# A change to a kernel

A Trainium2 kernel in raw Bass. Each change is traced through the code before it is run; then its result is given, and at the end why.

## The inputs

From the reference program:

~~~python
D_MODEL = 1024
BATCH = 1
SEQ = 512
DEPTH = 1
D_FF = 2816
ROPE_THETA = 10000.0
NORM_EPS = 1e-6
Q_BLOCK = 128
H_A = 8
Q_LORA = 384
KV_LORA = 256
D_NOPE = 64
D_ROPE_A = 32
D_V_A = 64
H_IDX = 8
D_IDX = 32
TOPK_MAX = 256
DIL_PAIRS = ((128, 1), (512, 4), (2048, 16))
N_GROUPS_B = 3
H_B = 4
D_HEAD_B = 64
N_MOD = 9
COLS = (Q_LORA, KV_LORA, D_ROPE_A, D_IDX, H_IDX, 3 * N_GROUPS_B * H_B * D_HEAD_B, 2 * D_MODEL)
D_IN = sum(COLS)
WIDTH_A = H_A * D_V_A
WIDTH_B = H_B * D_HEAD_B
D_MIX = D_MODEL
EPS = 1e-6
MLA_HEADS = 8
MLA_QK_NOPE = 64
MLA_QK_ROPE = 32
MLA_QK_DIM = MLA_QK_NOPE + MLA_QK_ROPE
MLA_V_DIM = 64
MLA_Q_RANK = 256
MLA_KV_RANK = 128
MLA_WIDTH = MLA_HEADS * MLA_V_DIM
ATTN_BLOCK = 128
RET_HEADS = 8
RET_HEAD_DIM = 64
RET_WIDTH = RET_HEADS * RET_HEAD_DIM
RET_CHUNK = 128
IN_SPLITS = (
    MLA_Q_RANK,
    MLA_KV_RANK,
    MLA_QK_ROPE,
    RET_WIDTH, RET_WIDTH, RET_WIDTH, RET_WIDTH,
)
IN_COLS = sum(IN_SPLITS)
PEER_HEADS = 8
PEER_N_KEYS = 128
def setup_inputs(seed=0):
    out = dict(first_inputs(seed))
    for name, value in second_inputs(seed + 1).items():
        if name != "x":
            out[name + "_2"] = value
    return out
def setup_inputs(seed=0):
    import zlib
    import numpy as np
    out = dict(_drawn_inputs(seed))
    spreads = {}
    factors = {'g_pre_ffn2': 2.712,
     'g_post_ffn2': 3.287,
     'g_q_norm_2': 8.0,
     'g_kv_norm_2': 5.061,
     'g_ret_norm_2': 18.271,
     'g_final_2': 7.821,
     'g_norm2_2': 5.245}
    for name, (base, spread) in spreads.items():
        noise = np.random.default_rng([zlib.crc32(name.encode()), seed]).standard_normal(out[name].shape)
        drawn = base * np.exp(spread * noise) if base else spread * noise
        out[name] = __import__('jax').numpy.asarray(drawn.astype(out[name].dtype))
    for name, factor in factors.items():
        out[name] = (out[name] * factor).astype(out[name].dtype)
    return out
~~~

## The kernel

This version passes the check below. Parts that the changes do not touch are left out, as marked.

~~~python
from contextlib import ExitStack
import numpy as np
import concourse.bass as bass
from concourse import mybir
F32 = mybir.dt.float32
F32R = mybir.dt.float32r
I32 = mybir.dt.int32
U32 = mybir.dt.uint32
ALU = mybir.AluOpType
ACT = mybir.ActivationFunctionType
AX = mybir.AxisListType
P = 128
# ... lines 13 to 57 left out
        at = sum(x.shape[1] for x in parts)
# ... lines 59 to 95 left out
        self.eng, self.sem, self.n = eng, sem, 0
# ... lines 97 to 103 left out
class Bufs:
    def __init__(self, nc):
        self.nc, self.sems = nc, []
    def sem(self, name):
        self.sems.append(self.nc.alloc_semaphore(name))
        return self.sems[-1]
    def split_pair(self, own, name, chunks):
        return [own.enter_context(self.nc.sbuf_tensor(f"{name}_{part}", [P, chunks, S], F32R)) for part in ("hi", "lo")]
# ... lines 112 to 124 left out
class WeightStream:
# ... lines 126 to 128 left out
        self.before, self.dmas_before = 0, 0
# ... lines 130 to 138 left out
        for at, k, src in srcs:
            w = src.shape[-1]
            sp.dma_start(self.raw[:, j, at:at + k * w].rearrange("p (k n) -> p k n", k=k), src).then_inc(self.arrived[j], 16)
    def round(self, act, n, j, dmas, width=SLOT, first=False):
# ... lines 143 to 145 left out
        self.nc.scalar.activation(self.hi[:, j, 0:width], self.raw[:, j, 0:width], ACT.Copy).then_inc(self.hi_done, 1)
    def rest(self, dve, n, j, width=SLOT):
        dve.wait_ge(self.hi_done, n + 1)
        self.nc.vector.tensor_tensor(self.lo[:, j, 0:width], self.raw[:, j, 0:width], self.hi[:, j, 0:width],
# ... lines 150 to 239 left out
MOD_W = 512
# ... lines 241 to 244 left out
def add_chunk(nc, b, dve, w, acc, c_at, part, before, terms=DC):
# ... lines 246 to 263 left out
    src, at = (d["w_mod"], n) if n < EARLY_1 else (d["w_ada_2"], n - EARLY_1)
# ... lines 265 to 311 left out
class LateModulation:
    def __init__(self, nc, b, d):
        self.nc, self.b = nc, b
        self.rows = [d[name].rearrange("a (k p) n -> p (a k) n", p=P) for name in ("w_mod", "w_ada_2")]
        flat = b.rows[:, :, :].rearrange("p a n -> p (a n)").rearrange("p (k n) -> p k n", n=MOD_W)
        self.w = [[flat[:, 0:4, :], flat[:, 4:8, :]], [flat[:, 8:12, :], b.feat[:, 4:8, :]]]
# ... lines 318 to 322 left out
    def load(self, sp, block, c, j, at, first=False):
# ... lines 324 to 336 left out
    def keep(self, dve, first, last):
        b = self.b
        dve.wait_ge(self.summed, last)
        for block, lo, hi, at in ((0, 0, LATE_1, EARLY_1 * MOD_COLS),
                                  (1, LATE_1, LATE_1 + LATE_2, NMOD1 + EARLY_2 * MOD_COLS)):
            c0, c1 = max(first, lo), min(last, hi)
# ... lines 343 to 346 left out
def stage_modulation_end(nc, b, late):
    N = LATE_1 + LATE_2
    with ExitStack() as own:
# ... lines 350 to 355 left out
        with nc.Block() as block:
# ... lines 357 to 390 left out
            def _(act):
                for n in range(12):
                    act.wait_ge(row_up, n + 1)
                    nc.scalar.activation(b.rows[:, n // 2, (n % 2) * 512:(n % 2) * 512 + 512], b.ps[:, 1 + n % 2, :],
                                         ACT.Copy).then_inc(row_out, 1)
def stage_norm_turn(nc, b, tag, scale_at, shift_at, h_hi, h_lo, lead=None, keep_tokens=None, prefetch=None, post_row=None, queries=None):
# ... lines 397 to 415 left out
    with nc.Block() as block:
# ... lines 417 to 435 left out
        def _(act):
# ... lines 437 to 454 left out
            if queries:
                act.wait_ge(queries_in, 16)
                for n in range(2):
                    nc.scalar.activation(u_hi[:, n, :, :], raw[:, n, :, :], ACT.Copy).then_inc(queries_hi, 1)
            for k in range(0, DC, 2):
# ... lines 460 to 464 left out
                nc.scalar.activation(h_hi[:, k, :], b.feat[:, k, :], ACT.Copy).then_inc(hi_done, 1)
                act.wait_ge(moved_act, k // 2 + 1)
                nc.scalar.activation(h_hi[:, k + 1, :], b.feat[:, k + 1, :], ACT.Copy).then_inc(hi_done, 1)
            if keep_tokens is not None:
                for n in range(2):
                    act.wait_ge(back, n + 1)
                    nc.scalar.activation(keep_tokens[:, n * 512:n * 512 + 512], b.ps[:, n, :], ACT.Copy)
# ... lines 472 to 540 left out
def stage_split(nc, b, tag, jobs, ws, next_jobs):
    hi_done = b.sem(f"{tag}_hi_done")
    chunks = [(src[:, k, :], hi[:, k, :], lo[:, k, :]) for src, hi, lo in jobs for k in range(src.shape[1])]
    with nc.Block() as block:
# ... lines 545 to 549 left out
        def _(act):
            for src, hi, _lo in chunks:
                nc.scalar.activation(hi, src, ACT.Copy).then_inc(hi_done, 1)
# ... lines 553 to 561 left out
def gate_up_slot(ws, sp, n, j, wg, wu, at, first=False):
    cols = bass.ds(at, P)
    ws.load(sp, n, j, [(0, DC, wg[:, :, cols]), (DC * P, DC, wu[:, :, cols])], first)
def stage_swiglu(nc, b, tag, wg, wu, w_down, h_hi, h_lo, ws, late=None):
# ... lines 566 to 572 left out
    with ExitStack() as own:
# ... lines 574 to 589 left out
        with nc.Block() as block:
# ... lines 591 to 617 left out
            def _(act):
                for part in range(2):
# ... lines 620 to 622 left out
                    def chunk(i, j, prepare=True, first=False):
# ... lines 624 to 634 left out
                        nc.scalar.activation(gu_hi[:, i * 2 + j, :], gu[:, j, :], ACT.Copy).then_inc(gu_hi_done, 1)
# ... lines 636 to 649 left out
            def _(dve):
                for part in range(2):
                    base, c0, n = slots[part], firsts[part], counts[part]
                    def chunk(i, j, first=False, last=False):
# ... lines 654 to 663 left out
                        if late:
                            if last:
# ... lines 666 to 674 left out
                    chunk(n // 2 - 1, 1, last=True)
# ... lines 676 to 770 left out
def stage_project(nc, b, tag, jobs, weights, ropes=(), copies=(), beside=None):
    slots, w, w_in = 2, weights.w, weights.w_in
    with ExitStack() as own:
# ... lines 774 to 794 left out
        with nc.Block() as block:
# ... lines 796 to 801 left out
            def _(pe):
                for n, (src, nk, lhsT, _s) in enumerate(jobs):
                    width = src.shape[-1]
                    pe.wait_ge(w_in[n % slots], 16 * (n // slots + 1))
                    for i in range(TT):
# ... lines 807 to 809 left out
                        for k in range(nk):
                            ins = mm(nc, b.ps[:, bank, 0:width], lhsT(k, i), w[:, n % slots, k, 0:width],
# ... lines 812 to 814 left out
            def _(act):
                for n, (src, _n, _l, stores) in enumerate(jobs):
                    for i in acts:
                        act.wait_ge(up, n * TT + i + 1)
                        for dst, ps in stores(i, b.ps[:, (n % 2) * TT + i, 0:src.shape[-1]]):
                            ins = nc.scalar.activation(dst, ps, ACT.Copy)
# ... lines 821 to 868 left out
def stage_project_split(nc, b, tag, jobs, ws, add_row=None, ropes=(), norms=(), norms_after=0, multiplied_slots=0):
    HALF = DC // 2
    with ExitStack() as own:
# ... lines 872 to 882 left out
        width = [job[0].shape[-1] for job in jobs]
# ... lines 884 to 930 left out
        def evacuate(eng, n, mine, copy, out):
            for i in mine:
                wait_up(eng, n, i)
                for dst, ps in jobs[n][2](i, b.ps[:, (n % 2) * TT + i, 0:width[n]]):
                    ins = copy(dst, ps)
                ins.then_inc(out, 1)
        with nc.Block() as block:
# ... lines 938 to 942 left out
            def _(act):
                for m in range(n_slots + 2):
                    if first <= m < n_slots:
                        job_round(ws, act, jobs, m)
                    if m >= 2 and m % 2 == 0 and add_row is None:
                        evacuate(act, m // 2 - 1, (0, 2), lambda dst, ps: nc.scalar.activation(dst, ps, ACT.Copy), out_act)
# ... lines 949 to 962 left out
                        if q < len(ropes) and ropes[q][0] <= m // 2 - 1:
                            rope(dve, q)
                            q += 1
                    if norms and m == 2 * norms_after + 4:
                        norm_scale(dve)
                assert q == len(ropes)
            if add_row is not None:
                @block.gpsimd
                def _(pool):
                    for n in range(len(jobs)):
                        at = slice(n * 512, (n + 1) * 512)
                        for i in range(TT):
                            pool.wait_ge(out_dve, n * TT + i + 1)
                            nc.gpsimd.tensor_tensor(b.x[:, i, at], b.x[:, i, at], b.tok[:, i, at], ALU.add)
            @block.tensor
            def _(pe):
                for m in range(multiplied_slots, n_slots):
                    n, half = m // 2, m % 2
                    w = width[n]
                    pe.wait_ge(ws.lo_done, ws.before + m + 1)
                    for i in range(TT):
                        if half == 0 and n >= 2:
                            pe.wait_ge(out_act if i % 2 == 0 else out_dve, (n - 2) * 2 + i // 2 + 1)
                        for k in range(HALF):
                            ins = split_products(nc, b.ps[:, (n % 2) * TT + i, 0:w], jobs[n][1](half * HALF + k, i),
                                                 ws.parts(m % 2, k * w, w), half == 0 and k == 0,
                                                 half == 1 and k == HALF - 1)
                        if i == TT - 1:
                            ins.then_inc(ws.used, 1)
                        elif half:
                            ins.then_inc(up, 1)
def stage_turn(nc, b, tag, jobs, prefetch=None):
    NB = 8
    turned = b.sem(f"{tag}_turned")
    out_act = b.sem(f"{tag}_out_act")
    out_dve = b.sem(f"{tag}_out_dve")
    with nc.Block() as block:
        if prefetch:
            @block.sync
            def _(sp):
                prefetch(sp)
        @block.tensor
        def _(pe):
            ident = b.const("identity")
            for n, (src, f, _d, _s) in enumerate(jobs):
                if n >= NB:
                    pe.wait_ge(out_act if n % 2 == 0 else out_dve, (n - NB) // 2 + 1)
                for i in range(TT):
                    ins = nc.tensor.transpose(b.ps[0:f, n % NB, i * P:(i + 1) * P], src(i), ident)
                ins.then_inc(turned, 1)
        @block.scalar
        def _(act):
            for n, (_src, f, dst, scale) in enumerate(jobs):
                if n % 2 == 0:
                    act.wait_ge(turned, n + 1)
                    nc.scalar.activation(dst, b.ps[0:f, n % NB, :], ACT.Copy,
                                         scale=1.0 if scale is None else scale).then_inc(out_act, 1)
        @block.vector
        def _(dve):
            for n, (_src, f, dst, scale) in enumerate(jobs):
                if n % 2:
                    dve.wait_ge(turned, n + 1)
                    if scale is None:
                        ins = nc.vector.tensor_copy(dst, b.ps[0:f, n % NB, :])
                    else:
                        ins = nc.vector.tensor_scalar(dst, b.ps[0:f, n % NB, :], scale, None, ALU.mult)
                    ins.then_inc(out_dve, 1)
def stage_attention_pairs(nc, b, tag, items, width, scale, bias_in=None, beside=None):
    N = len(items)
    NP = N // 2
    with ExitStack() as own:
        neg = own.enter_context(nc.sbuf_tensor(f"{tag}_neg", [P, 2, width], F32))
        prob = own.enter_context(nc.sbuf_tensor(f"{tag}_prob", [P, 4, width], F32))
        prob_t = own.enter_context(nc.sbuf_tensor(f"{tag}_prob_t", [P, 4, width], F32))
        neg_max = own.enter_context(nc.sbuf_tensor(f"{tag}_neg_max", [P, N], F32))
        total = own.enter_context(nc.sbuf_tensor(f"{tag}_total", [P, N], F32))
        inverse = own.enter_context(nc.sbuf_tensor(f"{tag}_inverse", [P, N], F32))
        scores_up = b.sem(f"{tag}_pair_scores_up")
        biased = b.sem(f"{tag}_biased")
        exp_done = b.sem(f"{tag}_exp_done")
# ... lines 1043 to 1055 stand in the diff
            at = DV * (n % 2)
            return b.ps[at:at + DV, 6 + n % 2, 0:P]
        with nc.Block() as block:
            @block.tensor
            def _(pe):
                ident = b.const("identity")
                def scores(p):
                    if p >= 1:
                        pe.wait_ge(biased, 2 * p)
                    for one, two in zip(items[2 * p][0], items[2 * p + 1][0]):
                        for n, (col, cols, lhsT, rhs) in ((2 * p, one), (2 * p + 1, two)):
                            ins = mm(nc, score_ps(n)[:, col:col + cols], lhsT, rhs, True, True)
# ... lines 1068 to 1080 stand in the diff
                        for n in (2 * p, 2 * p + 1):
                            ins = mm(nc, value_ps(n), items[n][2][k], prob_t[:, n % 4, k * P:(k + 1) * P], k == 0,
                                     k == size[n] // P - 1)
                    ins.then_inc(values_up, 1)
                for p in range(NP + 2):
                    if p < NP:
                        scores(p)
                    if 0 <= p - 1 < NP:
                        turn(2 * p - 2)
                    if p >= 2:
                        values(p - 2)
                    if 0 <= p - 1 < NP:
                        turn(2 * p - 1)
            @block.vector
            def _(dve):
                if bias_in:
                    dve.wait_ge(bias_in, 16)
                for p in range(NP + 1):
                    for n in (2 * p, 2 * p + 1):
                        if p < NP:
                            dve.wait_ge(scores_up, p + 1)
                            if n >= 2:
                                dve.wait_ge(exp_done, n - 1)
                            nc.vector.tensor_tensor_reduce(neg[:, n % 2, 0:size[n]], score_ps(n), items[n][1], -scale, 3e38,
                                                           ALU.add, ALU.min, neg_max[:, n:n + 1]).then_inc(biased, 1)
                    if p >= 1:
                        n = 2 * p - 2
# ... lines 1108 to 1114 stand in the diff
                            nc.vector.reciprocal(inverse[:, n:n + 1], total[:, n:n + 1]).then_inc(inverted, 1)
                    if beside and p < NP:
                        beside(dve, p)
            @block.gpsimd
            def _(pool):
                for n in range(N):
                    pool.wait_ge(inverted, n + 1)
                    nc.gpsimd.tensor_scalar(prob[:, n % 4, 0:size[n]], prob[:, n % 4, 0:size[n]], inverse[:, n:n + 1], None,
                                            ALU.mult).then_inc(scaled, 1)
            @block.scalar
            def _(act):
                for p in range(NP + 2):
                    for n in (2 * p, 2 * p + 1):
                        if p < NP:
                            act.wait_ge(biased, n + 1)
                            if n >= 4:
                                act.wait_ge(prob_up, n - 3)
                            nc.scalar.activation(prob[:, n % 4, 0:size[n]], neg[:, n % 2, 0:size[n]], ACT.Exp, bias=neg_max[:, n:n + 1],
                                                 scale=-1.0, accum_out=total[:, n:n + 1]).then_inc(exp_done, 1)
                    if 0 <= p - 1 < NP:
                        n = 2 * p - 1
# ... lines 1136 to 1142 stand in the diff
                            nc.scalar.activation(items[n][3], value_ps(n), ACT.Copy).then_inc(value_out, 1)
def stage_index_scores(nc, b, q_idx_t, k_idx_t, w_idx, score):
    FILL = -1e37
    items = [(i, h) for i in range(1, TT) for h in range(HEADS)]
    with ExitStack() as own:
        relu = own.enter_context(nc.sbuf_tensor("idx_relu", [P, 2, S], F32))
        up = b.sem("idx_up")
        relu_done = b.sem("idx_relu_done")
        added = b.sem("idx_added")
        with nc.Block() as block:
            @block.tensor
            def _(pe):
                for n, (i, h) in enumerate(items):
                    if n >= 4:
                        pe.wait_ge(relu_done, n - 3)
                    at = 32 * (h % 4)
                    mm(nc, b.ps[:, n % 4, 0:(i + 1) * P], q_idx_t[at:at + 32, h // 4, i * P:(i + 1) * P],
                       k_idx_t[at:at + 32, 0:(i + 1) * P], True, True).then_inc(up, 1)
            @block.scalar
            def _(act):
                for n, (i, h) in enumerate(items):
                    act.wait_ge(up, n + 1)
                    if n >= 2:
                        act.wait_ge(added, n - 1)
                    nc.scalar.activation(relu[:, n % 2, 0:(i + 1) * P], b.ps[:, n % 4, 0:(i + 1) * P], ACT.Relu,
                                         scale=(IDX * HEADS) ** -0.5).then_inc(relu_done, 1)
            @block.vector
            def _(dve):
                causal = b.const("causal_bias")
                for n, (i, h) in enumerate(items):
                    w = (i + 1) * P
                    dve.wait_ge(relu_done, n + 1)
                    if h:
                        dve.wait_ge(added, n)
                        ins = nc.vector.scalar_tensor_tensor(score[:, i, 0:w], relu[:, n % 2, 0:w], w_idx(i, h),
                                                             score[:, i, 0:w], ALU.mult, ALU.add)
                    else:
                        ins = nc.vector.tensor_scalar(score[:, i, 0:w], relu[:, n % 2, 0:w], w_idx(i, h), None, ALU.mult)
                    ins.then_inc(added, 1)
                dve.wait_ge(added, len(items))
                for i in range(1, TT):
                    nc.vector.scalar_tensor_tensor(score[:, i, i * P:(i + 1) * P], causal, FILL / NEG,
                                                   score[:, i, i * P:(i + 1) * P], ALU.mult, ALU.add)
class Selection:
    def __init__(self, nc, b, own, score):
        self.nc, self.score, self.done = nc, score, 0
        self.best = own.enter_context(nc.sbuf_tensor("idx_best", [P, 2, 8], F32))
        self.link = Chain(None, b.sem("select_chain"))
    def rounds(self, dve, count):
        TAKEN = -3e38
        EACH = TOPK // 8
        nc, link = self.nc, self.link
        link.eng = dve
        for _ in range(min(count, (TT - 1) * EACH - self.done)):
            i, r = self.done // EACH + 1, self.done % EACH
            row = self.score[:, i, 0:(i + 1) * P]
            link(nc.vector.max(self.best[:, r % 2, :], row))
            link(nc.vector.match_replace(row, self.best[:, r % 2, :], row, TAKEN))
            if r == EACH - 1:
                link(nc.vector.tensor_scalar(row, row, -2e38, NEG, ALU.is_gt, ALU.mult))
            self.done += 1
def stage_gated_up(nc, b, d, parts, h, o_a, o_b, z, ws, next_jobs, first_in):
    w_in_v = d["w_in"].rearrange("a (k p) n -> p (a k) n", p=P)
    up_a = d["w_up_a"].rearrange("a (k p) n -> p (a k) n", p=P)
    up_b = d["w_up_b"].rearrange("a (k p) n -> p (a k) n", p=P)
    KA, KB = o_a[0].shape[1], o_b[0].shape[1]
    with ExitStack() as own:
        chunks = [(src[:, k, :], hi[:, k, :], lo[:, k, :]) for src, hi, lo in parts for k in range(src.shape[1])]
        raw_second = own.enter_context(nc.sbuf_tensor("gated_w_second", [P, DC * P], F32))
        raw_first = b.rows[:, 0, :]
        first_hi = b.sem("gated_first_hi")
        first_lo = b.sem("gated_first_lo")
        split_hi = b.sem("gated_split_hi")
        split_lo = b.sem("gated_split_lo")
        sig = b.tok[:, 0:2, :].rearrange("p j (g n) -> p j g n", g=2)
        part = b.tok[:, 2:4, :].rearrange("p j (g n) -> p j g n", g=2)
        sig_done = b.sem("gated_sig")
        read = b.sem("gated_read")
        z_sum = b.sem("gated_z_sum")
        z_hi_done = b.sem("gated_z_hi")
        z_done = b.sem("gated_z")
        with nc.Block() as block:
# ... lines 1225 to 1270 left out
            def _(act):
                act.wait_ge(first_in, 16)
                nc.scalar.activation(ws.hi[:, 0, 0:DC * P], raw_first, ACT.Copy).then_inc(first_hi, 1)
                for n, (src, hi, _lo) in enumerate(chunks):
                    nc.scalar.activation(hi, src, ACT.Copy).then_inc(split_hi, 1)
                    if n == DC - 1:
                        act.wait_ge(ws.arrived[0], 32)
                        nc.scalar.activation(ws.hi[:, 0, DC * P:2 * DC * P], raw_second[:, :], ACT.Copy).then_inc(ws.hi_done, 1)
                ws.round(act, 1, 1, 32, (KA + KB) * P, first=True)
                act.wait_ge(split_lo, len(chunks))
                for m in range(DC):
# ... lines 1282 to 1293 left out
                    nc.scalar.activation(z[0][:, m, :], part[:, j, 0, :], ACT.Copy).then_inc(z_hi_done, 1)
# ... lines 1295 to 1338 left out
def stage_retention(nc, b, q_t, k_t, v, gate_t, weight, out_t, const_pack):
    NP = HEADS // 2
    with ExitStack() as own:
# ... lines 1342 to 1364 left out
        with nc.Block() as block:
# ... lines 1366 to 1454 left out
            def _(act):
                nc.scalar.activation(gate_t[:, :, :], gate_t[:, :, :], ACT.Silu).then_inc(gate_done, 1)
                for s in range(NP + 3):
# ... lines 1458 to 1464 left out
                    if 0 <= s - 2 < NP:
# ... lines 1466 to 1470 left out
                        nc.scalar.activation(y[:, p % 2, :], b.ps[:, 6 + p % 2, :], ACT.Copy).then_inc(kept_centred, 1)
                    if 0 <= s - 1 < NP:
# ... lines 1473 to 1476 left out
                        nc.scalar.activation(y[:, p % 2, :], b.ps[:, 4 + p % 2, :], ACT.Copy).then_inc(y_out, 1)
def stage_peer(nc, b, d, h, out, more_hots, u_hi, u_lo):
# ... lines 1479 to 1544 left out
    with ExitStack() as own:
        def sb(name, shape, dt=F32):
            return own.enter_context(nc.sbuf_tensor(name, shape, dt))
# ... lines 1548 to 1632 left out
        with nc.Block() as block:
# ... lines 1634 to 1747 left out
            def _(dve):
# ... lines 1749 to 1894 left out
                last = Chain(dve, final_chain)
                def store_ready(n, i):
                    dve.wait_ge(rooted, n + 1)
                    last(nc.vector.reciprocal(b.stat[:, i:i + 1], b.stat[:, i:i + 1]))
# ... lines 1899 to 1903 left out
                for m in range(NB):
# ... lines 1905 to 1917 left out
                    if m == NB - 5:
                        dve.wait_ge(x_back, 16)
                        dve.wait_ge(row_used, 2 * NE)
                        last(nc.vector.tensor_tensor(out_row, out_row, b.rows[:, 4, :], ALU.mult))
# ... lines 1922 to 1925 left out
                for i in range(ND):
                    y = b.ps[:, 2 * i:2 * i + 2, :].rearrange("p a n -> p (a n)")
                    dve.wait_ge(y_whole[i], 1)
                    last(nc.vector.tensor_tensor(b.tok[:, i, :], y, b.rows[:, 4, :], ALU.mult))
# ... lines 1930 to 1934 left out
            def _(act):
                def u_round(n):
# ... lines 1937 to 1940 left out
                    nc.scalar.activation(u_hi[:, n % 2, :, :].rearrange("p k c -> p (k c)"),
                                         u_raw[:, n // 2 % 2, n % 2, :, :].rearrange("p k c -> p (k c)"),
                                         ACT.Copy).then_inc(u_hi_done, 1)
                def v_round(m):
# ... lines 1945 to 1947 left out
                    nc.scalar.activation(v_hi[:, m % 2, :], v_raw[m // 2 % 2][:, m % 2, :], ACT.Copy).then_inc(v_hi_done, 1)
                def w_round(m):
# ... lines 1950 to 1952 left out
                    nc.scalar.activation(w_hi[:, m % 2, :], slots[(KEPT + m) % NS], ACT.Copy).then_inc(w_hi_done, 1)
# ... lines 1954 to 1960 left out
                def q_cols(g):
# ... lines 1962 to 1964 left out
                    nc.scalar.activation(q_ring[:, g % 4, :], b.ps[:, 6 + g % 2, :], ACT.Copy).then_inc(q_out, 1)
                def score_cols(g):
                    act.wait_ge(s_up, g + 1)
                    nc.scalar.activation(s[:, :, g, :], b.ps[:, g % 2, :].rearrange("p (i k) -> p i k", i=TT),
                                         ACT.Copy).then_inc(s_out, 1)
                def list_cols(i):
                    act.wait_ge(list_up, i + 1)
                    nc.scalar.activation(lists_t[:, i, :, :].rearrange("p a t -> p (a t)"), b.ps[:, 4, 0:3 * P],
                                         ACT.Copy).then_inc(list_out, 1)
# ... lines 1974 to 1976 left out
                def gate_cols(n):
# ... lines 1978 to 1985 left out
                    nc.scalar.activation(dst, b.ps[:, gate_banks[n % 4], :].rearrange("p (t k) -> p t k", t=BATCH),
                                         ACT.Copy).then_inc(gate_out, 1)
                    if q == PER_CHUNK - 1:
# ... lines 1989 to 1993 left out
                        nc.scalar.activation(near, stage[c % 2][:, KEPT:KEPT + QUAD, :], ACT.Copy).then_inc(gate_near, 1)
                nc.scalar.activation(iota_ps, b.const("iota"), ACT.Copy).then_inc(keys_up, 1)
                act.wait_ge(sub_up, 1)
                nc.scalar.activation(sub_keys_t.rearrange("p g k -> p (g k)"), b.ps[:, 5, 0:2 * P],
                                     ACT.Copy).then_inc(sub_out, 1)
# ... lines 1999 to 2005 left out
                nc.scalar.activation(keys_ps, keys[:, :], ACT.Copy).then_inc(keys_up, 1)
# ... lines 2007 to 2158 left out
def cols3(t, i, c0, heads, width):
    return t[:, i, c0:c0 + heads * width].rearrange("p (h c) -> p h c", c=width)
def job_ropes(b, n, t, c0, heads, pos, decay=None, width=DH, at=0, half=DH // 2, table=ROPE_A // 2):
    out = []
    for i in range(TT):
        v = cols3(t, i, c0, heads, width)
# ... lines 2165 to 2171 left out
    at = slice(pos * TT, (pos + 1) * TT)
# ... lines 2173 to 2311 left out
        ws.before, ws.dmas_before, ws.first = 2 * DC, 32 * DC, True
# ... lines 2313 to 2502 left out
~~~

## The check

Each version is built for the chip and then run in the instruction-level simulator with its race detector on. The run must end, and the outputs must be finite and agree with the reference within bounds. A version can fail by a data race, a semaphore race, a deadlock, NaN or inf, wrong values, a read of memory that it has not written, or a refusal by the build. The simulator fills memory that was never written with NaN and refuses most reads of bytes that still belong to an earlier tile.

## Change 1, to the kernel above

~~~diff
--- before.py
+++ after.py
@@ -1043,13 +1043,15 @@
         inverted = b.sem(f"{tag}_inverted")
         scaled = b.sem(f"{tag}_scaled")
         prob_up = b.sem(f"{tag}_prob_turned")
-        prob_out = b.sem(f"{tag}_prob_t_out")
+        prob_out = [b.sem(f"{tag}_prob_t_out_{by}") for by in ("vector", "scalar")]
         values_up = b.sem(f"{tag}_pair_values_up")
         value_out = b.sem(f"{tag}_value_out")
         flat = b.ps[:, :, :].rearrange("p k n -> p (k n)")
         size = [bias.shape[-1] for _p, bias, _v, _d in items]
+        turn_bufs = 2 if width <= 512 else 1
         def turn_ps(n):
-            return flat[:, 2048:2048 + size[n]]
+            at = 2048 + 512 * (n % turn_bufs)
+            return flat[:, at:at + size[n]]
         def score_ps(n):
             return flat[:, (n % 2) * 1024:(n % 2) * 1024 + size[n]]
         def value_ps(n):
@@ -1068,13 +1070,15 @@
                     ins.then_inc(scores_up, 1)
                 def turn(n):
                     pe.wait_ge(scaled, n + 1)
-                    if n >= 1:
-                        pe.wait_ge(prob_out, n)
+                    if n >= turn_bufs:
+                        last = n - turn_bufs
+                        pe.wait_ge(prob_out[last % 2], last // 2 + 1)
                     for k in range(size[n] // P):
                         ins = nc.tensor.transpose(turn_ps(n)[:, k * P:(k + 1) * P], prob[:, n % 4, k * P:(k + 1) * P], ident)
                     ins.then_inc(prob_up, 1)
                 def values(p):
-                    pe.wait_ge(prob_out, 2 * p + 2)
+                    pe.wait_ge(prob_out[0], p + 1)
+                    pe.wait_ge(prob_out[1], p + 1)
                     if p >= 1:
                         pe.wait_ge(value_out, 2 * p)
                     for k in range(size[2 * p] // P):
@@ -1108,7 +1112,7 @@
                         dve.wait_ge(prob_up, n + 1)
                         if p >= 3:
                             dve.wait_ge(values_up, p - 2)
-                        nc.vector.tensor_copy(prob_t[:, n % 4, 0:size[n]], turn_ps(n)).then_inc(prob_out, 1)
+                        nc.vector.tensor_copy(prob_t[:, n % 4, 0:size[n]], turn_ps(n)).then_inc(prob_out[0], 1)
                     for n in (2 * p, 2 * p + 1):
                         if p < NP:
                             dve.wait_ge(exp_done, n + 1)
@@ -1136,7 +1140,7 @@
                         act.wait_ge(prob_up, n + 1)
                         if p >= 3:
                             act.wait_ge(values_up, p - 2)
-                        nc.scalar.activation(prob_t[:, n % 4, 0:size[n]], turn_ps(n), ACT.Copy).then_inc(prob_out, 1)
+                        nc.scalar.activation(prob_t[:, n % 4, 0:size[n]], turn_ps(n), ACT.Copy).then_inc(prob_out[1], 1)
                     if p >= 2:
                         for n in (2 * p - 4, 2 * p - 3):
                             act.wait_ge(values_up, p - 1)
~~~

### Trace

1. The diff, hunk by hunk.
 - Hunk 1: `prob_out` becomes two semaphores, `_vector` and `_scalar`. `turn_bufs` is 2 when `width <= 512`, otherwise 1. `turn_ps(n)` starts at 2048 + 512 * (n % turn_bufs).
 - Hunk 2: `turn(n)` waits on the parity semaphore of item n - turn_bufs. `values(p)` waits on both semaphores for p + 1.
 - Hunk 3: the VectorE copy increments `prob_out[0]`.
 - Hunk 4: the ScalarE copy increments `prob_out[1]`.

2. Bank map. `flat` holds 8 banks of 512 fp32.
 - `score_ps(n)` starts at 0 or 1024, so it lies in banks 0-1 or 2-3.
 - `value_ps(n)` uses `b.ps[at:at + DV, 6 + n % 2, 0:P]`, banks 6 and 7.
 - With two buffers, `turn_ps` starts at 2048 (bank 4) or 2560 (bank 5). `size[n]` cannot exceed `width`, because `prob` and `prob_t` are sliced `0:size[n]`, so each region is at most 512 columns and the odd one ends at 3072.
 - With one buffer and up to 1024 columns the region is 2048 to 3072, as before.
 No overlap with banks 0-3 or 6-7. Each transpose writes 128 columns at a multiple of 128, so none crosses a bank.

3. Who increments what? The even copy sits in the vector block at `n = 2 * p - 2` for p = 1..NP, so `prob_out[0]` is incremented NP times by one engine, for n = 0, 2, 4, in that order. The odd copy sits in the scalar block at `n = 2 * p - 1` for p = 1..NP, so `prob_out[1]` gets NP increments from ScalarE, for n = 1, 3, 5. The Trainium skill states that both queues are strict FIFO. Item m therefore corresponds to value m // 2 + 1 of `prob_out[m % 2]`. Both waits in the diff use that number: `last // 2 + 1` and, for m = 2p and 2p + 1, `p + 1`. No semaphore has two incrementing engines now, so could a wait be met by the wrong increment? No: each count names one copy. No printed line still uses `prob_out` as a single semaphore.

4. Two-buffer case, first trips on TensorE.
 - p = 0: scores(0).
 - p = 1: scores(1) waits `biased` 2; turn(0) waits `scaled` 1 and writes bank 4; turn(1) waits `scaled` 2 and writes bank 5 with no copy wait, its first use.
 - p = 2: scores(2) waits `biased` 4; turn(2) has last = 0, waits `prob_out[0]` 1, the vector copy of item 0 out of bank 4; values(0) waits 1 and 1; turn(3) has last = 1, waits `prob_out[1]` 1, the scalar copy of item 1 out of bank 5.
 Each bank is rewritten only after its reader finished, as the increment is attached to the copy itself.

5. Can TensorE write a bank while another engine reads it? Turn(1) writes bank 5 while VectorE reads bank 4; ScalarE may read bank 5 while VectorE reads bank 4. The skill page on PSUM raises the collision error on one bank and quadrant, and different banks run clean. Even items stay with bank 4 and VectorE, odd with bank 5 and ScalarE. The readers wait `prob_up` n + 1, incremented by the last transpose of the item, and matmuls complete in program order. Turn(n+1) running early only raises `prob_up` further after item n is already whole.

6. One-buffer case. turn(1) has last = 0 and waits `prob_out[0]` 1; turn(2) has last = 1 and waits `prob_out[1]` 1; turn(3) waits `prob_out[0]` 2. TensorE passes these in order, so the earlier copies have also been observed. This is the old ordering exactly.

7. Did the dropped wait on copy n - 1 protect anything in SBUF?
 - `prob_t` slot n % 4: the copy of n = 4 at vector p = 3 waits `values_up` 1, values(0) having read slots 0 and 1; the scalar copy of n = 5 at p = 3 waits the same. For n = 6 and 7, p = 4 waits `values_up` 2.
 - `prob` slot: Exp n waits `prob_up` n - 3, so the transpose of n - 4 is done, and that followed `scaled` of n - 4, the pool's in-place write.
 - `neg` slot: the reduce of n waits `exp_done` n - 1.
 - values(p) reads slots of items 2p and 2p + 1, both covered by the two waits of p + 1.
 None depended on the removed order.

8. Could it hang? Middle trip, p = 3: turn(4) needs `prob_out[0]` 2, the vector copy at p = 2, which needs `prob_up` 3 from turn(2) at TensorE p = 2. values(1) needs counts 2 and 2 and `value_out` 2; ScalarE p = 2 issues the copy of item 3 (needs `prob_up` 4 from turn(3)) and then the outputs of items 0 and 1 (need `values_up` 1 from values(0)). turn(5) needs `prob_out[1]` 2, already met. `scaled` 5 needs `inverted` 5, at vector p = 2 after the copy of item 2. All point backwards.
 Last trips: p = NP issues turn(2NP - 2), values(NP - 2), turn(2NP - 1); p = NP + 1 waits NP on both semaphores, which receive exactly NP each. Closed.

9. Values accumulation: items 2p and 2p + 1 interleave in banks 6 and 7, so one group's first matmul cannot clear the other's bits. Transposes in bank 5 do not touch either bank. `beside` runs on VectorE only; its callers are left out. The printed `Selection.rounds` names SBUF tensors alone, so bank 5 is not shown in use by it.

10. Resources. Each call takes one extra semaphore; the total and any release in the left-out lines cannot be formed. Names differ by the `_vector` and `_scalar` suffix. No SBUF tensor grows, and operands keep their engines and memories.

11. Weighing. The riskiest new access is turn(1) writing bank 5 while item 0 is still being copied out of bank 4. It closes through `at = 2048 + 512 * (n % turn_bufs)` together with `pe.wait_ge(prob_out[last % 2], last // 2 + 1)` for reuse. The remaining uncertainty is the semaphore total. The forecast is that the version passes.

Verdict before the run: it passes the check (chance of passing: 93 in 100).

### Result

The version passed the check. It also gave the right result on a Trainium2 chip.

## Why change 1 passed

A near version failed with a semaphore race:

~~~text
SemaphoreRace: DVE (I-5643) increments semaphore 173:dsa_prob_t_out from 2 to 3 and is not ordered after PE (I-5322)'s wait for it >= 2, which can be met by Activation (I-5939) (incremented it to 2) and also by this update: on hardware the wait may pass after either.
~~~

From that version to this one:

~~~diff
--- before.py
+++ after.py
@@ -1044,5 +1044,5 @@
         scaled = b.sem(f"{tag}_scaled")
         prob_up = b.sem(f"{tag}_prob_turned")
-        prob_out = b.sem(f"{tag}_prob_t_out")
+        prob_out = [b.sem(f"{tag}_prob_t_out_{by}") for by in ("vector", "scalar")]
         values_up = b.sem(f"{tag}_pair_values_up")
         value_out = b.sem(f"{tag}_value_out")
@@ -1072,10 +1072,12 @@
                     pe.wait_ge(scaled, n + 1)
                     if n >= turn_bufs:
-                        pe.wait_ge(prob_out, n - turn_bufs + 1)
+                        last = n - turn_bufs
+                        pe.wait_ge(prob_out[last % 2], last // 2 + 1)
                     for k in range(size[n] // P):
                         ins = nc.tensor.transpose(turn_ps(n)[:, k * P:(k + 1) * P], prob[:, n % 4, k * P:(k + 1) * P], ident)
                     ins.then_inc(prob_up, 1)
                 def values(p):
-                    pe.wait_ge(prob_out, 2 * p + 2)
+                    pe.wait_ge(prob_out[0], p + 1)
+                    pe.wait_ge(prob_out[1], p + 1)
                     if p >= 1:
                         pe.wait_ge(value_out, 2 * p)
@@ -1111,5 +1113,5 @@
                         if p >= 3:
                             dve.wait_ge(values_up, p - 2)
-                        nc.vector.tensor_copy(prob_t[:, n % 4, 0:size[n]], turn_ps(n)).then_inc(prob_out, 1)
+                        nc.vector.tensor_copy(prob_t[:, n % 4, 0:size[n]], turn_ps(n)).then_inc(prob_out[0], 1)
                     for n in (2 * p, 2 * p + 1):
                         if p < NP:
@@ -1139,5 +1141,5 @@
                         if p >= 3:
                             act.wait_ge(values_up, p - 2)
-                        nc.scalar.activation(prob_t[:, n % 4, 0:size[n]], turn_ps(n), ACT.Copy).then_inc(prob_out, 1)
+                        nc.scalar.activation(prob_t[:, n % 4, 0:size[n]], turn_ps(n), ACT.Copy).then_inc(prob_out[1], 1)
                     if p >= 2:
                         for n in (2 * p - 4, 2 * p - 3):
~~~

The risky place is the count that lets TensorE reuse a turn buffer or read `prob_t`. With two buffers, `turn(2)` waits only for the copy of item 0, so VectorE may copy item 2 out before ScalarE has copied item 1.

The near version counted both engines' copies on one `prob_out`. `values(0)` waits there for `2 * p + 2` = 2, and `turn(3)` for `n - turn_bufs + 1` = 2. Both mean items 0 and 1, but items 0 and 2, both from VectorE, also make 2. The message says so: DVE increments "from 2 to 3" and is not ordered after PE's wait for "it >= 2", which Activation's increment or DVE's can meet. That increment, the semaphore's third and DVE's second, is item 2's copy; which PE wait I-5322 is, the message does not name.

The passing version gives each engine its own semaphore: `prob_out[last % 2], last // 2 + 1` for reuse, and `p + 1` on both in `values(p)`. Each has one incrementing engine with an in-order queue, so every value names one copy.

Before the change, one turn region made `turn(2)` wait for `prob_out` 2, so item 2's copy followed item 1's. The rule, that an increment which a wait does not count but which could stand in for one that it counts must be ordered after that wait or after the increments it counts, fits the message.

The trace in hindsight. Step 3 decided it: one incrementing engine per semaphore, with item m at value m // 2 + 1 of `prob_out[m % 2]`. Steps 4 and 6 tie that to buffer reuse, and step 8 to the last trips. The pass settles that the extra semaphores fit, the doubt left open in step 10. Step 9 rested partly on left-out callers of `beside`; the passing run shows no conflict there in the simulator, and the chip result was right. The trace did not spell out that, with a shared semaphore, item 2's copy could stand in for item 1's, which the near run exposed.

To carry over. When a change adds a second buffer between one producer and two copying engines that share a completion semaphore, check whether a later copy by one engine can supply the count meant for the other; one semaphore per copying engine makes each count name one copy.
